# A change to a kernel

A Trainium2 kernel in Tile. Each change is traced through the code before it is run; then its result is given, and at the end why.

## The inputs

From the reference program:

~~~python
D_MODEL = 1024
BATCH = 1
SEQ = 512
DEPTH = 2
CHUNK = 64
EPS = 1e-6
GLA_HEADS = 4
GLA_DK = D_MODEL // 8
GLA_DV = D_MODEL // 4
GLA_RANK = 16
GLA_TAU = 16.0
MLSTM_HEADS = 4
MLSTM_DK = D_MODEL // 8
MLSTM_DV = D_MODEL // 4
MLSTM_CONV = 4
SSD_HEAD_DIM = 64
SSD_INNER = D_MODEL
SSD_HEADS = SSD_INNER // SSD_HEAD_DIM
SSD_GROUPS = 2
SSD_STATE = 128
SSD_CONV = 4
D_FF = 2816
FFN_CONV = 3
N_BRANCH = 3
GLA_QK = GLA_HEADS * GLA_DK
GLA_V = GLA_HEADS * GLA_DV
MLSTM_QK = MLSTM_HEADS * MLSTM_DK
MLSTM_V = MLSTM_HEADS * MLSTM_DV
SSD_BC = SSD_GROUPS * SSD_STATE
SSD_CONV_DIM = SSD_INNER + 2 * SSD_BC
IN_SIZES = (GLA_QK, GLA_QK, GLA_V, GLA_RANK, GLA_V, 2 * MLSTM_QK, MLSTM_V, MLSTM_HEADS, MLSTM_HEADS, MLSTM_V, SSD_INNER, SSD_CONV_DIM, SSD_HEADS, N_BRANCH * D_MODEL)
D_IN = sum(IN_SIZES)
SPLIT_POINTS = tuple(int(s) for s in np.cumsum(IN_SIZES)[:-1])
kernel_name = 'hybrid_gla_mlstm_ssd_convffn'
~~~

The reference program's inputs, by name, type and shape:

~~~text
x: float32 [1, 512, 1024]
norm_mix: float32 [2, 1024]
w_in: float32 [2, 1024, 11816]
gla_wa: float32 [2, 16, 512]
gla_ba: float32 [2, 512]
gla_norm: float32 [2, 1024]
mlstm_conv_w: float32 [2, 4, 1024]
mlstm_conv_b: float32 [2, 1024]
mlstm_bi: float32 [2, 4]
mlstm_bf: float32 [2, 4]
mlstm_norm: float32 [2, 1024]
ssd_conv_w: float32 [2, 4, 1536]
ssd_conv_b: float32 [2, 1536]
ssd_dt_bias: float32 [2, 16]
ssd_a_log: float32 [2, 16]
ssd_d: float32 [2, 16]
ssd_norm: float32 [2, 1024]
gate_b: float32 [2, 3072]
w_branch: float32 [2, 3, 1024, 1024]
w_out: float32 [2, 1024, 1024]
norm_ffn: float32 [2, 1024]
w_up: float32 [2, 1024, 5632]
ffn_conv_w: float32 [2, 3, 5632]
ffn_conv_b: float32 [2, 5632]
w_down: float32 [2, 2816, 1024]
norm_final: float32 [1024]
~~~

## The kernel

This version passes the check below.

~~~python
from contextlib import ExitStack
import numpy as np
import concourse.bass as bass
import concourse.tile as tile
from concourse import mybir
from concourse._compat import with_exitstack
F32 = mybir.dt.float32
F32R = mybir.dt.float32r
I32 = mybir.dt.int32
AF = mybir.ActivationFunctionType
ALU = mybir.AluOpType
PSUM = bass.MemoryType.PSUM
DRAM = bass.MemoryType.DRAM
P = 128
L = 2
D = 1024
T = 512
KT = D // P
NB = T // P
EPS = 1e-6
DFF = 2816
NFF = DFF // P
HALF = NFF // 2
BIG = -1.0e30
SIZES = dict(gq=512, gk=512, gv=1024, ga=16, gg=1024, mqk=1024, mv=1024, mi=4, mf=4, mo=1024, sz=1024, sxbc=1536,
             sdt=16, gates=3072)
OFF = {}
_o = 0
for _n, _s in SIZES.items():
    OFF[_n] = _o
    _o += _s
PAR = {}
_o = 0
for _n, _s in dict(nm=8, ba=4, gn=8, mn=8, dd=8, gb=24, mcw=32, mcb=8, scw=48, scb=12, sn=8, nf=8, fcw=132, fcb=44,
                   rb=1, al=1, nz=8).items():
    PAR[_n] = _o
    _o += _s
NPAR = _o
HLO, HHI = PAR["gn"], PAR["gb"] + 24
CST = dict(ident=0, ones=128, neg=256, tri=384, scan=512, sgn=1024, mrow=1025, srow=1026)
NCST = 1027
MIX = ["S"]
for _g in range(2):
    MIX += [("sxbc", 1024 + 128 * _g), ("sxbc", 1280 + 128 * _g)]
    MIX += [("sxbc", 512 * _g + 128 * _i) for _i in range(4)]
NSSD = len(MIX)
for _h in range(4):
    MIX += [("gq", 128 * _h), ("gk", 128 * _h), ("gv", 256 * _h), ("gv", 256 * _h + 128)]
for _g in range(2):
    MIX += [("sz", 512 * _g + 128 * _i) for _i in range(4)]
SSD_AHEAD = 2
for _i in range(4 + SSD_AHEAD - 1):
    if _i < 4:
        MIX += [("gates", 2048 + 256 * _i), ("gates", 2048 + 256 * _i + 128)]
    if _i >= SSD_AHEAD - 1:
        _j = _i - SSD_AHEAD + 1
        MIX += [("wb", 2, 256 * _j), ("wb", 2, 256 * _j + 128)]
for _h in range(4):
    MIX += [("mqk", 128 * _h), ("mqk", 512 + 128 * _h), ("mv", 256 * _h), ("mv", 256 * _h + 128)]
for _h in range(4):
    MIX += [("gg", 256 * _h), ("gg", 256 * _h + 128)]
for _i in range(4):
    MIX += [("gates", 256 * _i), ("gates", 256 * _i + 128)]
    MIX += [("wb", 0, 256 * _i), ("wb", 0, 256 * _i + 128)]
for _h in range(4):
    MIX += [("mo", 256 * _h), ("mo", 256 * _h + 128)]
for _i in range(4):
    MIX += [("gates", 1024 + 256 * _i), ("gates", 1024 + 256 * _i + 128)]
    MIX += [("wb", 1, 256 * _i), ("wb", 1, 256 * _i + 128)]
for _i in range(8):
    MIX += [("wo", 128 * _i)]
NMIX = len(MIX)
N8 = NMIX + 2 * NFF
FFN_UP = (list(range(HALF + 2)), list(range(HALF + 2, NFF)))
class Bg:
    def __init__(self):
        self.g = []
    def add(self, gen):
        self.g.append(gen)
    def tick(self):
        for gen in list(self.g):
            try:
                next(gen)
            except StopIteration:
                self.g.remove(gen)
    def drain(self, cond):
        n = 0
        while not cond():
            self.tick()
            n += 1
            assert n < 1000
        return n
class Blocks:
    def __init__(self, tiles):
        self.tiles = tiles
    def blk(self, b, cols):
        return self.tiles[b // 2][:, b % 2, cols]
class Kern:
    def __init__(self, ctx, tc, xT, w8, w11, par, wa, cst, out):
        self.tc, self.nc = tc, tc.nc
        nc = self.nc
        self.out = out
        self.w8, self.w11 = w8, w11
        pool = lambda name, bufs, **k: ctx.enter_context(tc.tile_pool(name=name, bufs=bufs, **k))
        self.pc = pool("pc", 1)
        self.ph = pool("ph", 1)
        self.pw = pool("pw", 2)
        self.pt = pool("pt", T_BUFS)
        self.ps = pool("ps", 1)
        self.pacc = pool("pacc", 4, space=PSUM)
        self.pm = pool("pm", 4, space=PSUM)
        self.pd = pool("pd", 2, space=DRAM)
        self.n = 0
        self.dq = nc.sync
        self.wide = False
        self.cst = self.pc.tile([P, NCST], F32, name="cst")
        self.cst_in, self.par_in = cst, par
        c = self.cst
        self.ident = c[:, 0:128]
        self.ones = c[:, 128:256]
        self.neg4 = c[:, 256:384].unsqueeze(1).to_broadcast([P, NB, P])
        self.scanmask = c[:, 512:1024]
        self.sgn = c[:, CST["sgn"]:CST["sgn"] + 1]
        self.mrow = c[:, CST["mrow"]:CST["mrow"] + 1]
        self.srow = c[:, CST["srow"]:CST["srow"] + 1]
        self.tri4f = c[:, 384:512].unsqueeze(1).to_broadcast([P, NB, P])
        self.tri4 = c[:, 384:512].bitcast(I32).unsqueeze(1).to_broadcast([P, NB, P])
        self.wa_in = wa
        self.pars = []
        for l in range(L):
            self.pars.append(self.pc.tile([P, NPAR], F32, name=f"par{l}"))
        self.par = self.pars[0]
        self.h = [None] * KT
        self.xT = xT
        self.kept = xT
        self.sct = [self.pc.tile([P, NB, P], F32, name=f"sct{i}") for i in range(2)]
        for s in self.sct:
            nc.gpsimd.memset(s, 0.0)
        self.nsct = 0
        self.bg = Bg()
        self.chunks = []
        for l in range(L):
            i = 0
            while i < NMIX:
                n = 1 if i == NSSD - 1 else 2
                self.chunks.append((0, l * N8 + i, KT, n))
                i += n
            for half in range(2):
                for i in FFN_UP[half]:
                    self.chunks.append((0, l * N8 + NMIX + 2 * i, KT, 2))
                for i in range(KT):
                    self.chunks.append((1, (l * 2 + half) * KT + i, HALF, 1))
        self.cc = 0
        self.raw_q = []
        self.load_at = [0, 0]
        self.prep_at = [0, 0]
        self.split = {}
    def t(self, name="t", shape=(P, T), dt=F32):
        self.n += 1
        return self.pt.tile(list(shape), dt, tag="t", name=f"{name}_{self.n}")
    def small(self, shape, name, bufs=2):
        self.n += 1
        return self.ps.tile(list(shape), F32, tag=name, name=f"{name}_{self.n}", bufs=bufs)
    def acc(self):
        self.n += 1
        if self.wide and self.n % 2:
            return self.mps()
        return self.pacc.tile([P, T], F32, tag="acc", name=f"acc_{self.n}")
    def mps(self):
        self.n += 1
        return self.pm.tile([P, T], F32, tag="m", name=f"m_{self.n}")
    def col(self, name, i=0):
        o = PAR[name] + i
        return self.par[:, o:o + 1]
    def act(self, out, in_, func=AF.Copy, bias=0.0, scale=1.0):
        return self.nc.scalar.activation(out, in_, func, bias=bias, scale=scale)
    def tt(self, out, a, b, op):
        return self.nc.vector.tensor_tensor(out, a, b, op=op)
    def mul(self, out, a, b):
        return self.tt(out, a, b, ALU.mult)
    def stt(self, out, a, s, b, op0, op1):
        return self.nc.vector.scalar_tensor_tensor(out, a, s, b, op0=op0, op1=op1)
    def mm(self, out, lhsT, rhs, start=True, stop=True):
        return self.nc.tensor.matmul(out, lhsT, rhs, start=start, stop=stop)
    def transpose(self, out, x):
        return self.nc.tensor.transpose(out, x, self.ident)
    def pair(self, name):
        return (self.t(name + "h", dt=F32R), self.t(name + "l", dt=F32R))
    def split_tile(self, y, name="y"):
        hi, lo = self.pair(name)
        self.act(hi, y)
        self.tt(lo, y, hi.bitcast(F32), ALU.subtract)
        return hi, lo
    def load(self):
        c, j = self.load_at
        if c >= len(self.chunks):
            return
        src, idx, nk, n = self.chunks[c]
        self.n += 1
        raw = self.pw.tile([P, nk * P], F32, tag="raw", name=f"raw_{self.n}", bufs=RAW_BUFS)
        w = self.w8 if src == 0 else self.w11
        self.nc.sync.dma_start(raw, w[idx + j])
        self.raw_q.append(raw)
        self.load_at = [c, j + 1] if j + 1 < n else [c + 1, 0]
    def start(self):
        nc = self.nc
        nc.sync.dma_start(self.pars[0], self.par_in[0])
        half = KT // 2
        raws = []
        for j in range(2):
            self.n += 1
            raws.append(self.pw.tile([P, KT * P], F32, tag="raw", name=f"raw_{self.n}", bufs=RAW_BUFS))
        self.n += 1
        wh, wl = (self.pw.tile([P, KT, 2 * P], F32R, tag=t, name=f"{t}_{self.n}", bufs=W_BUFS) for t in ("wh", "wl"))
        self.split[0] = (wh, wl)
        for i in range(KT):
            self.h[i] = self.t("h")
        for k in range(2):
            ks = slice(k * half, (k + 1) * half)
            cs = slice(k * half * P, (k + 1) * half * P)
            nc.sync.dma_start(self.h[k * half], self.xT[:, k * half, :])
            for j in range(2):
                nc.sync.dma_start(raws[j][:, cs], self.w8[j][:, cs])
            for i in range(k * half + 1, (k + 1) * half):
                nc.sync.dma_start(self.h[i], self.xT[:, i, :])
        nc.sync.dma_start(self.cst, self.cst_in)
        for k in range(2):
            ks = slice(k * half, (k + 1) * half)
            cs = slice(k * half * P, (k + 1) * half * P)
            for j in range(2):
                r = raws[j][:, cs].rearrange("p (k c) -> p k c", c=P)
                o = slice(j * P, (j + 1) * P)
                self.act(wh[:, ks, o], r)
                self.tt(wl[:, ks, o], r, wh[:, ks, o].bitcast(F32), ALU.subtract)
            for i in range(k * half, (k + 1) * half):
                self.norm_tile(i)
                self.h[i] = None
        self.load_at, self.prep_at = [1, 0], [1, 0]
        self.load()
        nc.sync.dma_start(self.pars[1], self.par_in[1])
        for _ in range(RAW_BUFS - 1):
            self.load()
    def prep(self):
        with self.tc.high_priority(PREP_PRIO):
            self.prep_()
    def prep_(self):
        c, j = self.prep_at
        if c >= len(self.chunks):
            return
        if not self.raw_q:
            self.load()
        src, idx, nk, n = self.chunks[c]
        raw = self.raw_q.pop(0)
        if j == 0:
            self.n += 1
            self.split[c] = (
                self.pw.tile([P, nk, n * P], F32R, tag="wh", name=f"wh_{self.n}", bufs=W_BUFS),
                self.pw.tile([P, nk, n * P], F32R, tag="wl", name=f"wl_{self.n}", bufs=W_BUFS))
        wh, wl = self.split[c]
        wh, wl = wh[:, :, j * P:(j + 1) * P], wl[:, :, j * P:(j + 1) * P]
        r = raw.rearrange("p (k c) -> p k c", c=P)
        self.act(wh, r)
        self.tt(wl, r, wh.bitcast(F32), ALU.subtract)
        self.load()
        self.prep_at = [c, j + 1] if j + 1 < n else [c + 1, 0]
    def take(self):
        while self.prep_at[0] <= self.cc:
            self.prep()
        w = self.split.pop(self.cc)
        self.cc += 1
        return w
    def ahead(self):
        if self.prep_at[0] <= self.cc:
            self.prep()
    def after_unit(self):
        self.ahead()
        self.bg.tick()
    def first(self, out, ps):
        with self.tc.high_priority(EV_PRIO):
            self.mul(out, ps, self.rstd)
    def prods(self, ps, w, xs, cols, ks, first, last):
        wh, wl = w
        for k in ks:
            xh, xl = xs[k]
            for a, b in ((wh, xh), (wh, xl), (wl, xh)):
                self.mm(ps, a[:, k, cols], b, start=(k == first and a is wh and b is xh),
                        stop=(k == last and a is wl))
    def units(self, xs, evacs, boundary=False, mid=None):
        nk = len(xs)
        ws = [self.take()]
        n = ws[0][0].shape[2] // P
        if boundary and n == 1 and len(evacs) > 1:
            ws.append(self.take())
        cols = [(ws[0], slice(i * P, (i + 1) * P)) for i in range(n)]
        if len(ws) > 1:
            cols.append((ws[1], slice(0, P)))
        if boundary and len(cols) == 2:
            pss = [self.acc(), self.acc()]
            half = nk - 1 if mid else nk // 2
            plan = [(0, range(nk - 1)), (1, range(half)), (0, [nk - 1]), (1, range(half, nk))]
            for i, ks in plan:
                if mid is not None and i == 0 and len(ks) == 1:
                    with self.tc.high_priority(MID_PRIO):
                        mid[0]()
                self.prods(pss[i], cols[i][0], xs, cols[i][1], ks, 0, nk - 1)
                if mid is None and i == 0 and len(ks) == 1:
                    evacs[0](pss[0])
                    self.after_unit()
            if mid is not None:
                with self.tc.high_priority(MID_PRIO):
                    mid[1]()
                evacs[0](pss[0])
                self.after_unit()
            evacs[1](pss[1])
            self.after_unit()
        else:
            for (w, cs), ev in zip(cols, evacs):
                ps = self.acc()
                self.prods(ps, w, xs, cs, range(nk), 0, nk - 1)
                ev(ps)
                self.after_unit()
    def units_tok(self, xs, evac):
        wh, wl = self.take()
        for half in range(2):
            ps = self.acc()
            for b2 in range(2):
                b = 2 * half + b2
                o = ps[:, b2 * 256:(b2 + 1) * 256]
                for k in range(KT):
                    xh, xl = xs[k]
                    for a, w in ((xh, wh), (xl, wh), (xh, wl)):
                        self.mm(o, a[:, b * P:(b + 1) * P], w[:, k, :],
                                start=(k == 0 and a is xh and w is wh), stop=(k == KT - 1 and w is wl))
            evac(half, ps)
            self.after_unit()
    def norm_begin(self, par, gname):
        self.sq = None
        self.u = []
        self.gcol = par[:, PAR[gname]:PAR[gname] + KT]
    def norm_tile(self, i, keep=None):
        hi, lo = (self.ph.tile([P, T], F32R, name=f"u{c}{i}_{self.n}", tag=f"u{c}{i}") for c in "hl")
        self.n += 1
        g = self.gcol[:, i:i + 1]
        self.act(hi, self.h[i], AF.Copy, scale=g)
        self.stt(lo, self.h[i], g, hi.bitcast(F32), ALU.mult, ALU.subtract)
        self.u.append((hi, lo))
        self.square_tile(i)
        if keep is not None:
            self.nc.sync.dma_start(keep[:, i, :], self.h[i])
    def square_tile(self, i):
        q = self.t("sq")
        self.act(q, self.h[i], AF.Square)
        if self.sq is not None:
            self.tt(q, q, self.sq, ALU.add)
        self.sq = q
    def norm_end(self):
        ps = self.mps()
        self.colsum(ps, 0, self.sq)
        x, rc, s = (self.small([P, NB], n) for n in ("nx", "rcol", "nt"))
        self.nc.vector.tensor_scalar(x, ps[:, 0:NB], 1.0 / D, EPS, op0=ALU.mult, op1=ALU.add)
        self.rsqrt(rc, x, s)
        self.rcol = rc
        self.sq = None
    def norm_rows_of_cols(self):
        self.rstd = self.t("rstd")
        self.act(self.rstd, self.rows_of_cols(self.rcol))
    def rsqrt(self, y, x, s=None):
        self.nc.vector.tensor_scalar(y.bitcast(I32), x.bitcast(I32), -0.5, float(0x5F3759DF), op0=ALU.mult, op1=ALU.add)
        if s is None:
            s = self.t("nt")[:x.shape[0]]
        for _ in range(3):
            self.mul(s, x, y)
            self.stt(s, s, -0.5, y, ALU.mult, ALU.mult)
            self.stt(y, s, 1.5, y, ALU.add, ALU.mult)
    def conv(self, ps, taps, wname, wi, nt, bname, bi):
        x = self.t("cx")
        self.first(x, ps)
        c = self.t("cc")
        self.act(c, x, AF.Identity, bias=self.col(bname, bi), scale=self.col(wname, (taps - 1) * nt + wi))
        for j in range(1, taps):
            self.stt(c[:, j:], x[:, :T - j], self.col(wname, (taps - 1 - j) * nt + wi), c[:, j:], ALU.mult, ALU.add)
        return c, x
    def silu2(self, c, th=None):
        th = self.t("th") if th is None else th
        self.act(th, c, AF.Tanh, scale=0.5)
        self.stt(c, th, 1.0, c, ALU.add, ALU.mult)
        return c
    def bcast(self, row, parts=P, out=None, cols=slice(0, T)):
        o = self.t("bc") if out is None else out
        self.dq.dma_start(o, row.partition_broadcast(parts))
        return o
    def rows(self, ps):
        nc = self.nc
        blk = lambda b: slice(b * P, (b + 1) * P)
        sm = self.t("sm")
        self.first(sm, ps)
        self.sm = sm
        rbs = self.small([P, 2], "rbs")
        self.mul(rbs[:, 0:1], self.col("rb"), self.sgn)
        mcol = self.small([P, 1], "mcol")
        zs = self.t("zs")
        self.act(zs, sm, AF.Identity, bias=rbs[:, 0:1], scale=self.sgn)
        la = self.ph.tile([P, 5, T], F32, tag="la", name=f"la_{self.n}")
        self.n += 1
        ag, ab = [la[:, h] for h in range(4)], la[:, 4]
        self.act(ab, zs, AF.Abs)
        zg = []
        yield
        for h in range(4):
            p2 = self.mps()
            self.mm(p2, self.wa[:, h * P:(h + 1) * P], sm)
            z = self.t("zg")
            self.act(z, p2, AF.Identity, bias=self.col("ba", h))
            self.act(ag[h], p2, AF.Abs, bias=self.col("ba", h))
            zg.append(z)
            if h == 1:
                yield
        yield
        self.act(la, la, AF.Exp, scale=-1.0)
        ex = self.small([P, 1], "ex")
        self.act(ex, self.col("al"), AF.Exp)
        self.mul(mcol, ex, self.mrow)
        u = self.t("u1")
        nc.vector.tensor_scalar(u, ab, 1.0, None, op0=ALU.add)
        d1 = self.t("d1")
        self.stt(d1, u, -1.0, ab, ALU.add, ALU.subtract)
        self.act(la, la, AF.Ln, bias=1.0)
        for _ in range(RY1):
            yield
        self.tt(u, ab, d1, ALU.subtract)
        sp = d1
        self.stt(sp, zs, 0.0, u, ALU.max, ALU.add)
        lf = u
        self.act(lf, sp, AF.Copy, scale=mcol[:, 0:1])
        bt = self.t("bt")
        nc.vector.tensor_tensor_scan(bt, self.scanmask, lf, 0.0, op0=ALU.mult, op1=ALU.add)
        q = slice(96, 128)
        ig = self.t("ig")
        self.act(ig[q], zs[64:96], AF.Copy)
        m = self.t("mm")
        nc.vector.tensor_tensor_scan(m[q], lf[q], ig[q], 0.0, op0=ALU.add, op1=ALU.max)
        ra, rb = self.t("ra"), self.t("rb")
        self.act(ra, bt, AF.Copy, scale=-1.0)
        self.tt(ra[q], ig[q], bt[q], ALU.subtract)
        r1 = self.t("r1")
        self.tt(r1[q], bt[q], m[q], ALU.subtract)
        for _ in range(RY2):
            yield
        eb = self.t("eb")
        s = slice(32, 64)
        self.act(eb[s], bt[s], AF.Exp)
        si = ig
        self.act(si[q, blk(0)], r1[q, blk(0)], AF.Exp)
        for b in range(1, NB):
            self.act(si[q, blk(b)], r1[q, blk(b)], AF.Exp, bias=m[q, b * P - 1:b * P])
        em = lf
        self.act(em[q], m[q], AF.Exp, scale=-1.0)
        self.act(rb, sp, AF.Copy, scale=self.srow)
        for b in range(NB):
            self.act(rb[q, blk(b)], ra[q, blk(b)], AF.Exp, bias=r1[q, b * P + P - 1:b * P + P])
        wd = ab
        for b in range(NB):
            self.act(wd[s, blk(b)], bt[s, blk(b)], AF.Exp, scale=-1.0, bias=bt[s, b * P + P - 1:b * P + P])
        self.mul(wd[s], wd[s], rb[s])
        self.act(rb[64:96], wd[s], AF.Copy)
        el = self.small([P, NB], "el")
        self.act(el[s], eb[s, P - 1::P], AF.Copy)
        dr = self.pd.tile([64, T], F32, name=f"dr_{self.n}", tag="dr")
        de = self.pd.tile([16, NB], F32, name=f"de_{self.n}", tag="de")
        self.n += 1
        g = self.dq
        g.dma_start(dr[16:32], bt[32:48])
        g.dma_start(dr[32:48], eb[32:48])
        g.dma_start(de, el[32:48])
        g.dma_start(dr[0:4], r1[96:100])
        g.dma_start(dr[4:8], si[96:100])
        g.dma_start(dr[8:12], em[96:100])
        self.dr = dr
        self.elb = self.small([P, 16, NB], "elb", 1)
        g.dma_start(self.elb, de.partition_broadcast(P))
        yield
        self.ca, self.cb = self.small([P, NB, P], "ca", 1), self.small([P, NB, P], "cb", 1)
        for src, dst in ((ra, self.ca), (rb, self.cb)):
            p2 = self.mps()
            for b in range(NB):
                self.transpose(p2[:, blk(b)], src[:, blk(b)])
            self.act(dst, p2.rearrange("p (b c) -> p b c", b=NB))
        self.rows_ready = True
        yield
        for h in range(4):
            self.stt(zg[h], zg[h], 0.0, ag[h], ALU.min, ALU.subtract)
            bb = ag[h]
            nc.vector.tensor_tensor_scan(bb, self.scanmask, zg[h], 0.0, op0=ALU.mult, op1=ALU.add)
            self.gb[h] = bb
            if h % 2:
                yield
    def gla_head(self, h, rsum):
        nc = self.nc
        blk = lambda b: slice(b * P, (b + 1) * P)
        while self.gb[h] is None:
            yield
        B, qs, ks, v = self.gb[h], self.gq[h], self.gk[h], self.gv[h]
        nb = self.small([P, 3, NB], "gnb")
        nc.vector.tensor_scalar(nb[:, 0], B[:, 63::P], -1.0 / 16, None, op0=ALU.mult)
        nc.vector.tensor_scalar(nb[:, 1], B[:, 63::P], 1.0 / 16, None, op0=ALU.mult)
        nc.vector.tensor_scalar(nb[:, 2], B[:, P - 1::P], 1.0 / 16, None, op0=ALU.mult)
        eq, ek, es, e2 = (self.t("ge") for _ in range(4))
        for b in range(NB):
            self.act(eq[:, blk(b)], B[:, blk(b)], AF.Exp, scale=1.0 / 16, bias=nb[:, 0, b:b + 1])
            self.act(ek[:, blk(b)], B[:, blk(b)], AF.Exp, scale=-1.0 / 16, bias=nb[:, 1, b:b + 1])
        yield
        for b in range(NB - 1):
            self.act(es[:, blk(b)], B[:, blk(b)], AF.Exp, scale=-1.0 / 16, bias=nb[:, 2, b:b + 1])
        self.act(e2[:, P:], B[:, P:], AF.Exp, scale=1.0 / 16)
        dec = self.small([P, NB], "gdec")
        self.act(dec[:, 1:], e2[:, 2 * P - 1::P], AF.Copy)
        self.gb[h] = None
        self.mul(eq, eq, qs)
        self.mul(ek, ek, ks)
        self.tt(es[:, :3 * P], es[:, :3 * P], ks[:, :3 * P], ALU.mult)
        self.tt(e2[:, P:], e2[:, P:], qs[:, P:], ALU.mult)
        yield
        p1, p2 = self.mps(), self.mps()
        for b in range(NB):
            self.mm(p1[:, blk(b)], ek[:, blk(b)], eq[:, blk(b)])
        for b in range(NB - 1):
            self.transpose(p2[:, blk(b)], es[:, blk(b)])
        sct = self.sct[self.nsct % 2]
        self.nsct += 1
        nc.vector.copy_predicated(sct, self.tri4, p1.rearrange("p (b c) -> p b c", b=NB))
        kt = self.t("kt")
        self.act(kt[:, :3 * P], p2[:, :3 * P])
        yield
        p1, p2 = self.mps(), self.mps()
        self.mm(p1[:, 0:256], kt[:, blk(0)], v.blk(0, slice(0, 256)))
        self.mm(p1[:, 256:512], kt[:, blk(1)], v.blk(1, slice(0, 256)))
        self.mm(p2[:, 0:256], kt[:, blk(2)], v.blk(2, slice(0, 256)))
        S = [None] + [self.small([P, 258], "st", 6) for _ in range(3)]
        self.act(S[1][:, :256], p1[:, 0:256])
        self.stt(S[2][:, :256], S[1][:, :256], dec[:, 1:2], p1[:, 256:512], ALU.mult, ALU.add)
        self.stt(S[3][:, :256], S[2][:, :256], dec[:, 2:3], p2[:, 0:256], ALU.mult, ALU.add)
        yield
        og = yield from self.mix_out(h, v, sct, S, e2, "gn", rsum)
        self.og[h] = og
    def mix_out(self, h, v, sc, S, qd, gname, rsum):
        blk = lambda b: slice(b * P, (b + 1) * P)
        og, sqs = [], []
        for j in range(2):
            po = self.mps()
            vc = slice(j * P, (j + 1) * P)
            for b in range(NB):
                self.mm(po[:, blk(b)], v.blk(b, vc), sc[:, b, :], stop=(b == 0))
                if b:
                    self.mm(po[:, blk(b)], S[b][:, vc], qd[:, blk(b)], start=False)
            o, q = self.t("og"), self.t("sqo")
            self.act(q, po, AF.Square)
            self.act(o, po, AF.Copy, scale=self.halfp(gname, 2 * h + j))
            og.append(o)
            sqs.append(q)
            if j == 0:
                yield
        self.tt(sqs[0], sqs[0], sqs[1], ALU.add)
        for _ in range(MOY):
            yield
        pr = self.mps()
        q = slice(32 * h, 32 * h + 32)
        self.mm(pr[q], self.ones[:, :32], sqs[0])
        self.act(rsum[q], pr[q])
        return og
    def halfp(self, name, i):
        o = PAR[name] - HLO + i
        return self.hpar[:, o:o + 1]
    def mlstm_head(self, h, rsum, rden):
        nc = self.nc
        blk = lambda b: slice(b * P, (b + 1) * P)
        q2, k2, v = self.mq[h], self.mk[h], self.mv[h]
        R1, SI = self.bcast(self.dr[h:h + 1]), self.bcast(self.dr[4 + h:5 + h])
        yield
        const = 0.25 * 128.0 ** -0.5
        self.tt(R1.rearrange("p (b c) -> p b c", b=NB), R1.rearrange("p (b c) -> p b c", b=NB), self.neg4, ALU.add)
        yield
        p1, p2 = self.mps(), self.mps()
        for b in range(NB):
            self.mm(p1[:, blk(b)], k2[:, blk(b)], q2[:, blk(b)])
        for b in range(NB - 1):
            self.transpose(p2[:, blk(b)], k2[:, blk(b)])
        kt = self.t("kt")
        for b in range(NB - 1):
            self.act(kt[:, blk(b)], p2[:, blk(b)], AF.Copy, scale=self.cb[:, b, 96 + h:97 + h])
        for b in range(NB):
            self.act(R1[:, blk(b)], R1[:, blk(b)], AF.Exp, bias=self.ca[:, b, 96 + h:97 + h])
        wt = R1
        self.stt(wt, p1, const, R1, ALU.mult, ALU.mult)
        dec = self.small([P, NB], "gdec")
        self.act(dec[:, 1:], SI[:, 2 * P - 1::P], AF.Copy)
        self.stt(SI[:, P:], q2[:, P:], const, SI[:, P:], ALU.mult, ALU.mult)
        yield
        S = [None] + [self.small([P, 258], "st", 6) for _ in range(3)]
        for b in range(NB - 1):
            p1 = self.mps()
            self.mm(p1[:, :258], kt[:, blk(b)], v.blk(b, slice(0, 258)))
            if b == 0:
                self.act(S[1], p1[:, :258])
            else:
                self.stt(S[b + 1], S[b], dec[:, b:b + 1], p1[:, :258], ALU.mult, ALU.add)
        yield
        q = slice(32 * h, 32 * h + 32)
        pr = self.mps()
        rd = pr[q]
        for b in range(NB):
            self.mm(rd[:, blk(b)], self.ones[:, :32], wt[:, blk(b)], stop=(b == 0))
            if b:
                self.mm(rd[:, blk(b)], S[b][:, 256:257].to_broadcast([P, 32]), SI[:, blk(b)], start=False)
        self.act(rden[q], rd, AF.Abs)
        og = yield from self.mix_out(h, v, wt.rearrange("p (b c) -> p b c", b=NB), S, SI, "mn", rsum)
        self.og2[h] = og
    def norm_rows(self, rsum, nh, width, eps, den=None, rden=None):
        r = slice(0, 32 * nh)
        x = self.t("rx")
        if den is None:
            self.nc.vector.tensor_scalar(x[r], rsum[r], 1.0 / width, eps, op0=ALU.mult, op1=ALU.add)
        else:
            d = self.t("rd")
            self.tt(d, rden, den, ALU.max)
            self.nc.vector.tensor_scalar(d, d, 1.0e18, None, op0=ALU.min)
            self.stt(d, d, eps, d, ALU.mult, ALU.mult)
            self.stt(x, rsum, 1.0 / width, d, ALU.mult, ALU.add)
        yield
        y = self.t("ry")
        self.rsqrt(y[r], x[r])
        dn = self.pd.tile([4, T], F32, name=f"dn_{self.n}", tag="dn")
        self.n += 1
        for i in range(nh):
            self.dq.dma_start(dn[i:i + 1], y[32 * i:32 * i + 1])
        yield
        self.rr = []
        for i in range(nh):
            self.rr.append(self.bcast(dn[i:i + 1]))
    def colsum(self, ps, o, q):
        for b in range(NB):
            self.mm(ps[:, o + b:o + b + 1], q[:, b * P:(b + 1) * P], self.ones[:, 0:1])
    def rows_of_cols(self, y):
        ps = self.mps()
        for b in range(NB):
            self.mm(ps[:, b * P:(b + 1) * P], y[:, b:b + 1].to_broadcast([P, P]), self.ident)
        return ps
    def ssd_group(self, g):
        nc = self.nc
        blk = lambda b: slice(b * P, (b + 1) * P)
        while not self.rows_ready or self.sc[g] is None:
            yield
        B2, C2 = self.sb[g], self.sc[g]
        ca, cb, dr = self.ca, self.cb, self.dr
        p1, p2 = self.mps(), self.mps()
        for b in range(NB):
            self.mm(p1[:, blk(b)], B2[:, blk(b)], C2[:, blk(b)])
        for b in range(NB - 1):
            self.transpose(p2[:, blk(b)], B2[:, blk(b)])
        cbt = self.t("cbt")
        bt = self.t("btk")
        self.mul(cbt.rearrange("p (b c) -> p b c", b=NB), p1.rearrange("p (b c) -> p b c", b=NB), self.tri4f)
        self.act(bt[:, :3 * P], p2[:, :3 * P])
        self.sb[g] = None
        yield
        xw = [self.t("xw") for _ in range(NB - 1)]
        xd = []
        for i in range(4):
            while self.sx[4 * g + i] is None:
                yield
            x2 = self.sx[4 * g + i]
            p1 = self.mps()
            for b in range(NB):
                self.transpose(p1[:, blk(b)], x2[:, blk(b)])
            xt = self.t("xd")
            j = 8 * g + 2 * i
            for b in range(NB):
                src = p1[:, blk(b)].rearrange("p (h c) -> p h c", h=2)
                w = cb[:, b, 32 + j:34 + j].unsqueeze(2).to_broadcast([P, 2, 64])
                self.mul(xt[:, blk(b)].rearrange("p (h c) -> p h c", h=2), src, w)
                if b < NB - 1:
                    w = cb[:, b, 64 + j:66 + j].unsqueeze(2).to_broadcast([P, 2, 64])
                    self.mul(xw[b][:, i * P:(i + 1) * P].rearrange("p (h c) -> p h c", h=2), src, w)
            xd.append(xt)
            yield
        S = [None]
        for b in range(NB - 1):
            p1 = self.mps()
            self.mm(p1, bt[:, blk(b)], xw[b])
            s = self.t("ss")
            if b == 0:
                self.act(s, p1)
            else:
                w = self.elb[:, 8 * g:8 * g + 8, b:b + 1].to_broadcast([P, 8, 64])
                self.mul(s.rearrange("p (h c) -> p h c", h=8), S[b].rearrange("p (h c) -> p h c", h=8), w)
                self.tt(s, s, p1, ALU.add)
            S.append(s)
        yield
        r4 = lambda a: a.rearrange("p (b c) -> p b c", b=NB)
        def mixes(i):
            r = []
            for jj in range(2):
                hd = 8 * g + 2 * i + jj
                e = self.bcast(dr[16 + hd:17 + hd])
                for b in range(NB):
                    nc.vector.tensor_scalar(e[:, blk(b)], e[:, blk(b)], ca[:, b, 32 + hd:33 + hd], 0.0, op0=ALU.add,
                                            op1=ALU.min)
                self.act(e, e, AF.Exp)
                self.mul(e, e, cbt)
                r.append(e)
            hd = 8 * g + 2 * i
            e2 = self.t("eb2")
            self.dq.dma_start(e2[0:64], dr[32 + hd:33 + hd].partition_broadcast(64))
            self.dq.dma_start(e2[64:128], dr[33 + hd:34 + hd].partition_broadcast(64))
            return r + [e2]
        q = []
        for i in range(4 + SSD_LEAD):
            if i < 4:
                q.append(mixes(i))
                yield
            i -= SSD_LEAD
            if i < 0:
                continue
            m0, m1, e2 = q.pop(0)
            p1, p2 = self.mps(), self.mps()
            for b in range(NB):
                for jj, m in enumerate((m0, m1)):
                    self.mm(p1[64 * jj:64 * jj + 64, blk(b)], xd[i][:, b * P + 64 * jj:b * P + 64 * jj + 64],
                            m[:, blk(b)])
            for b in range(1, NB):
                self.mm(p2[:, blk(b)], S[b][:, i * P:(i + 1) * P], C2[:, blk(b)])
            y = self.t("y")
            self.stt(y, self.sx[4 * g + i], self.halfp("dd", 4 * g + i), p1, ALU.mult, ALU.add)
            self.tt(e2[:, P:], e2[:, P:], p2[:, P:], ALU.mult)
            self.tt(y[:, P:], y[:, P:], e2[:, P:], ALU.add)
            self.sx[4 * g + i] = None
            self.sy[4 * g + i] = y
            yield
    def layer(self, l):
        nc = self.nc
        bg = self.bg
        self.par = self.pars[l]
        self.wa = self.pc.tile([P, T], F32, name=f"wa{l}", tag="wa", bufs=1)
        self.dq.dma_start(self.wa, self.wa_in[l])
        self.hpar = self.pc.tile([P, HHI - HLO], F32, name=f"hpar{l}", tag="hpar", bufs=2)
        nc.vector.tensor_scalar(self.hpar, self.par[:, HLO:HHI], 0.5, None, op0=ALU.mult)
        self.rows_ready = False
        self.gb = [None] * 4
        self.gq, self.gk, self.gv = [None] * 4, [None] * 4, [None] * 4
        self.mq, self.mk, self.mv = [None] * 4, [None] * 4, [None] * 4
        self.og, self.og2 = [None] * 4, [None] * 4
        self.sb, self.sc, self.sx, self.sy = [None] * 2, [None] * 2, [None] * 8, [None] * 8
        self.zacc = [None] * 8
        full = lambda xs: all(x is not None for x in xs)
        u = self.u
        def evx(i, store, j):
            def ev(ps):
                store[j] = self.silu2(*self.conv(ps, 4, "scw", i, 12, "scb", i))
            return ev
        evs = [lambda ps: bg.add(self.rows(ps))]
        for g in range(2):
            evs += [evx(8 + g, self.sb, g), evx(10 + g, self.sc, g)]
            evs += [evx(4 * g + i, self.sx, 4 * g + i) for i in range(4)]
        bg.add(self.ssd_group(0))
        bg.add(self.ssd_group(1))
        for i in range(0, NSSD, 2):
            self.wide = i < WIDE
            self.units(u, evs[i:i + 2], boundary=(i == 0), mid=(self.norm_end, self.norm_rows_of_cols))
        for h in range(4):
            def evq(ps):
                self.gq[h] = self.t("gq")
                with self.tc.high_priority(EV_PRIO):
                    self.stt(self.gq[h], ps, 128.0 ** -0.5, self.rstd, ALU.mult, ALU.mult)
            def evk(ps):
                self.gk[h] = self.t("gk")
                self.first(self.gk[h], ps)
            self.units(u, [evq, evk])
            self.gv[h] = Blocks([self.t("v", (P, 2, 258)) for _ in range(2)])
            self.units_tok(u, lambda half, ps: self.evac_tok(half, ps, self.gv[h]))
        bg.drain(lambda: full(self.sy))
        rsum_g = self.t("rsg")
        bg.add(self.stagger([self.gla_head(h, rsum_g) for h in range(4)], GLA_LAG))
        sqs, ready, ys, done_s = [None, None], [], [], []
        def fin_s(g):
            while g not in ready:
                yield
            for _ in range(SQY):
                yield
            ps = self.mps()
            self.colsum(ps, 0, sqs[g])
            var, r = self.small([P, NB], "svar"), self.small([P, NB], "sr")
            nc.vector.tensor_scalar(var, ps[:, 0:NB], 1.0 / 512, 4 * EPS, op0=ALU.mult, op1=ALU.add)
            with self.tc.high_priority(EV_PRIO):
                self.rsqrt(r, var, self.small([P, NB], "srt"))
            yield
            rr = self.rows_of_cols(r)
            for j in range(4 * g, 4 * g + 4):
                y = self.sy[j]
                self.stt(y, y, self.col("sn", j), rr, ALU.mult, ALU.mult)
                ys.append(self.split_tile(y))
                self.sy[j] = None
                if j % 2:
                    yield
            if g == 1:
                done_s.append(ys)
        bg.add(fin_s(0))
        bg.add(fin_s(1))
        for g in range(2):
            for i in range(2):
                def evz(ps, j):
                    s = self.t("sz")
                    self.first(s, ps)
                    s = self.silu2(s)
                    y = self.sy[j]
                    self.mul(y, y, s)
                    q = self.t("sq")
                    self.act(q, y, AF.Square)
                    if sqs[g] is not None:
                        self.tt(q, q, sqs[g], ALU.add)
                    sqs[g] = q
                    if j % 4 == 3:
                        ready.append(g)
                j = 4 * g + 2 * i
                self.units(u, [lambda ps: evz(ps, j), lambda ps: evz(ps, j + 1)])
        self.branch(u, 2, done_s, 0, SSD_AHEAD)
        for h in range(4):
            def evm(ps, i, store):
                store[h] = self.silu2(*self.conv(ps, 4, "mcw", i, 8, "mcb", i))
            self.units(u, [lambda ps: evm(ps, h, self.mq), lambda ps: evm(ps, 4 + h, self.mk)])
            self.mv[h] = Blocks([self.t("v", (P, 2, 258)) for _ in range(2)])
            for x in self.mv[h].tiles:
                nc.gpsimd.memset(x[:, :, 256:258], 1.0)
            self.units_tok(u, lambda half, ps: self.evac_tok(half, ps, self.mv[h]))
        bg.drain(lambda: full(self.og))
        done_g = []
        gg = {}
        def fin_g():
            yield from self.norm_rows(rsum_g, 4, 256, EPS)
            rr = self.rr
            yield
            ys = []
            for j in range(8):
                o = self.og[j // 2][j % 2]
                self.mul(o, o, rr[j // 2])
                while j not in gg:
                    yield
                self.tt(o, o, gg.pop(j), ALU.mult)
                ys.append(self.split_tile(o))
                if j % 2:
                    yield
            done_g.append(ys)
        bg.add(fin_g())
        for h in range(4):
            def evg(ps, j):
                s = self.t("gg")
                self.first(s, ps)
                gg[j] = self.silu2(s)
            self.units(u, [lambda ps: evg(ps, 2 * h), lambda ps: evg(ps, 2 * h + 1)])
        bg.drain(lambda: bool(done_g))
        rden, rsum_m = self.t("rden"), self.t("rsm")
        bg.add(self.stagger([self.mlstm_head(h, rsum_m, rden) for h in range(4)], MLS_LAG))
        self.branch(u, 0, done_g, 1)
        bg.drain(lambda: full(self.og2))
        emq = self.t("emq")
        for h in range(4):
            self.dq.dma_start(emq[32 * h:32 * h + 32], self.dr[8 + h:9 + h].partition_broadcast(32))
        done_m = []
        mo = {}
        def fin_m():
            yield from self.norm_rows(rsum_m, 4, 256, EPS, den=emq, rden=rden)
            rr = self.rr
            yield
            ys = []
            for j in range(8):
                o = self.og2[j // 2][j % 2]
                self.mul(o, o, rr[j // 2])
                while j not in mo:
                    yield
                self.stt(o, mo.pop(j), 1.0, o, ALU.add, ALU.mult)
                ys.append(self.split_tile(o))
                if j % 2:
                    yield
            done_m.append(ys)
        bg.add(fin_m())
        for h in range(4):
            def evo(ps, j):
                s = self.t("mo")
                self.first(s, ps)
                self.act(s, s, AF.Tanh, scale=0.5)
                mo[j] = s
            self.units(u, [lambda ps: evo(ps, 2 * h), lambda ps: evo(ps, 2 * h + 1)])
        self.branch(u, 1, done_m, 2)
        merged = self.merged
        self.norm_begin(self.par, "nf")
        self.load_h()
        def evw(ps, i):
            self.stt(self.h[i], ps, 0.5, self.h[i], ALU.mult, ALU.add)
            self.norm_tile(i)
        for i in range(4):
            self.units(merged, [lambda ps: evw(ps, 2 * i), lambda ps: evw(ps, 2 * i + 1)], boundary=(i == 0))
        self.ffn(l)
    def stagger(self, gens, n):
        for g in gens:
            self.bg.add(g)
            for _ in range(n):
                yield
    def evac_tok(self, half, ps, v):
        for b2 in range(2):
            b = 2 * half + b2
            with self.tc.high_priority(EV_PRIO):
                self.act(v.blk(b, slice(0, 256)), ps[:, b2 * 256:(b2 + 1) * 256], AF.Copy,
                         scale=self.rcol[:, b:b + 1])
    def branch(self, u, k, done, stage, ahead=1):
        if stage == 2:
            self.merged = []
        G = {}
        def evg(ps, j):
            s = self.t("G")
            self.first(s, ps)
            self.act(s, s, AF.Tanh, scale=0.5, bias=self.halfp("gb", 8 * k + j))
            G[j] = s
        def evz(ps, j):
            g = G.pop(j)
            self.stt(g, g, 1.0, ps, ALU.add, ALU.mult)
            if stage == 0:
                self.zacc[j] = g
            else:
                z = self.zacc[j]
                self.tt(z, z, g, ALU.add)
                if stage == 2:
                    self.merged.append(self.split_tile(z))
                    self.zacc[j] = None
        for i in range(3 + ahead):
            if i < 4:
                self.units(u, [lambda ps: evg(ps, 2 * i), lambda ps: evg(ps, 2 * i + 1)])
            j = i - ahead + 1
            if j >= 0:
                self.bg.drain(lambda: bool(done))
                self.units(done[0], [lambda ps: evz(ps, 2 * j), lambda ps: evz(ps, 2 * j + 1)], boundary=(j == 0))
    def ffn(self, l):
        u = self.u
        last = l == L - 1
        self.wide = True
        hidden = []
        for half in range(2):
            for i in FFN_UP[half]:
                cs = []
                def evg(ps):
                    cs.append(self.silu2(*self.conv(ps, 3, "fcw", i, 44, "fcb", i)))
                def evv(ps):
                    c, _ = self.conv(ps, 3, "fcw", NFF + i, 44, "fcb", NFF + i)
                    self.tt(c, c, cs[0], ALU.mult)
                    hidden.append(self.split_tile(c, "a"))
                self.units(u, [evg, evv], boundary=(i == 0), mid=(self.norm_end, self.norm_rows_of_cols))
            acts = hidden[half * HALF:(half + 1) * HALF]
            if half == 1:
                if last:
                    self.sq = None
                else:
                    self.norm_begin(self.pars[l + 1], "nm")
                    self.kept = self.pd.tile([P, KT, T], F32, name=f"kept{l}", tag="kept", bufs=1)
            def evd(ps, i):
                self.stt(self.h[i], ps, 0.5, self.h[i], ALU.mult, ALU.add)
                if half == 1:
                    if last:
                        self.square_tile(i)
                    else:
                        self.norm_tile(i, self.kept)
                        self.h[i] = None
            for i in range(0, KT, 2):
                if i == 0 and half == 1:
                    self.units(acts, [lambda ps: evd(ps, 0), lambda ps: evd(ps, 1)], boundary=True)
                else:
                    self.units(acts, [lambda ps: evd(ps, i)])
                    if last and half == 1 and i + 1 == KT - 1:
                        self.finish(acts)
                    else:
                        self.units(acts, [lambda ps: evd(ps, i + 1)])
    def finish(self, xs):
        nc = self.nc
        w = self.take()
        sums, i, nk, hb = self.sq, KT - 1, len(xs), NB // 2
        pss = [self.acc(), self.acc()]
        stats = [self.mps(), self.mps()]
        cs = [slice(0, T // 2), slice(T // 2, T)]
        q = self.t("sq")
        sub = lambda x, c: tuple(tuple(a[:, c] for a in y) for y in x)
        def stat(s):
            with self.tc.high_priority(300):
                self.stt(self.h[i][:, cs[s]], pss[s][:, :T // 2], 0.5, self.h[i][:, cs[s]], ALU.mult, ALU.add)
            self.act(q[:, cs[s]], self.h[i][:, cs[s]], AF.Square)
            for b in range(hb):
                bs = slice((s * hb + b) * P, (s * hb + b + 1) * P)
                self.mm(stats[s][:, b:b + 1], sums[:, bs], self.ones[:, 0:1], stop=False)
                ins = self.mm(stats[s][:, b:b + 1], q[:, bs], self.ones[:, 0:1], start=False)
            return ins
        def norm(s):
            x, r, t = (self.small([P, hb], n) for n in ("nx", "rcol", "nt"))
            ps = self.mps()
            with self.tc.high_priority(300):
                nc.vector.tensor_scalar(x, stats[s][:, 0:hb], 1.0 / D, EPS, op0=ALU.mult, op1=ALU.add)
                self.rsqrt(r, x, t)
                for b in range(hb):
                    self.mm(ps[:, b * P:(b + 1) * P], r[:, b:b + 1].to_broadcast([P, P]), self.ident)
            for j in range(KT):
                if j % 2 == 0:
                    o = self.t("out", (P, 2, T // 2))
                self.stt(o[:, j % 2], self.h[j][:, cs[s]], self.col("nz", j), ps[:, :T // 2], ALU.mult, ALU.mult)
                if j % 2:
                    nc.sync.dma_start(self.out[:, j - 1:j + 1, cs[s]], o)
        self.prods(pss[0][:, :T // 2], w, sub(xs, cs[0]), slice(0, P), range(nk), 0, nk - 1)
        self.prods(pss[1][:, :T // 2], w, sub(xs, cs[1]), slice(0, P), range(nk // 2), 0, nk - 1)
        ins = stat(0)
        with self.tc.issue_after(ins.ins):
            self.prods(pss[1][:, :T // 2], w, sub(xs, cs[1]), slice(0, P), range(nk // 2, nk), 0, nk - 1)
        norm(0)
        stat(1)
        norm(1)
    def load_h(self):
        for i in range(KT):
            self.h[i] = self.t("h")
            self.nc.sync.dma_start(self.h[i], self.kept[:, i, :])
    def run(self):
        nc = self.nc
        self.norm_begin(self.pars[0], "nm")
        for _ in range(WARM):
            self.mm(self.mps(), self.sct[0][:, 0], self.sct[0].rearrange("p b c -> p (b c)"))
        self.start()
        for l in range(L):
            self.layer(l)
T_BUFS = 42
RAW_BUFS = 4
W_BUFS = 2
GLA_LAG = 2
MLS_LAG = 3
MOY = 2
SSD_LEAD = 1
WIDE = 2
MID_PRIO = 600
WARM = 3
SQY = 1
RY1 = 3
RY2 = 3
PREP_PRIO = 300
EV_PRIO = 300
@with_exitstack
def hybrid_trunk(ctx, tc, xT, w8, w11, par, wa, cst, out):
    k = Kern(ctx, tc, xT, w8, w11, par, wa, cst, out)
    k.run()
def _tiles(w):
    kk, c = w.shape
    return w.reshape(kk // P, P, c // P, P).transpose(2, 1, 0, 3).reshape(c // P, P, kk)
def _cols(v):
    return v.reshape(-1, P).T
def _layout(a):
    f = np.float32
    w8, w11, par, wa = [], [], [], []
    for l in range(L):
        win = a["w_in"][l]
        wt = {}
        for n in ("sxbc", "gq", "gk", "gv", "sz", "gates", "mqk", "mv", "gg", "mo"):
            wt[n] = _tiles(win[:, OFF[n]:OFF[n] + SIZES[n]])
        part = lambda n: win[:, OFF[n]:OFF[n] + SIZES[n]]
        z = lambda n: np.zeros((D, n), f)
        small = np.concatenate([part("ga"), z(16), part("sdt"), z(16), part("mi"), z(28), part("mf"), z(28)], axis=1)
        wb = [_tiles(a["w_branch"][l, k]) for k in range(3)]
        wo = _tiles(a["w_out"][l])
        for m in MIX:
            if m == "S":
                w8.append(_tiles(small)[0])
            elif m[0] == "wb":
                w8.append(wb[m[1]][m[2] // P])
            elif m[0] == "wo":
                w8.append(wo[m[1] // P])
            else:
                w8.append(wt[m[0]][m[1] // P])
        up = _tiles(a["w_up"][l])
        for i in range(NFF):
            w8 += [up[i], up[NFF + i]]
        for half in range(2):
            w11 += list(_tiles(a["w_down"][l, half * HALF * P:(half + 1) * HALF * P]))
        rb = np.concatenate([np.zeros(32, f), a["ssd_dt_bias"][l], np.zeros(16, f), a["mlstm_bi"][l], np.zeros(28, f),
                             a["mlstm_bf"][l], np.zeros(28, f)])
        al = np.concatenate([np.zeros(32, f), a["ssd_a_log"][l], np.zeros(80, f)])
        q = dict(nm=a["norm_mix"][l], ba=a["gla_ba"][l], gn=a["gla_norm"][l], mn=a["mlstm_norm"][l],
                 dd=np.repeat(a["ssd_d"][l], 64), gb=a["gate_b"][l], mcw=a["mlstm_conv_w"][l],
                 mcb=a["mlstm_conv_b"][l], scw=a["ssd_conv_w"][l], scb=a["ssd_conv_b"][l], sn=a["ssd_norm"][l],
                 nf=a["norm_ffn"][l], fcw=a["ffn_conv_w"][l], fcb=a["ffn_conv_b"][l], rb=rb, al=al, nz=a["norm_final"])
        par.append(np.concatenate([_cols(q[n]) for n in PAR], axis=1))
        wa.append(np.concatenate([a["gla_wa"][l], np.zeros((P - 16, T), f)], axis=0))
    cst = np.zeros((P, NCST), f)
    i = np.arange(P)
    cst[:, 0:128] = np.eye(P)
    cst[:, 128:256] = 1.0
    cst[:, 256:384] = np.where(i[:, None] > i[None, :], BIG, 0.0)
    cst[:, 384:512] = i[:, None] <= i[None, :]
    cst[:, 512:1024] = np.arange(T) % P != 0
    cst[:, CST["sgn"]] = 1.0
    cst[96:100, CST["sgn"]] = -1.0
    cst[32:48, CST["mrow"]] = -1.0
    cst[96:100, CST["mrow"]] = -1.0
    cst[32:48, CST["srow"]] = 0.125
    x = a["x"][0].T.reshape(KT, P, T).transpose(1, 0, 2)
    arrays = dict(xT=x, w8=np.stack(w8), w11=np.stack(w11), par=np.stack(par), wa=np.stack(wa), cst=cst)
    return {k: np.ascontiguousarray(v) for k, v in arrays.items()}
def kernel(**inputs):
    import concourse.bacc as _bacc
    import concourse.tile as _tile
    from concourse import mybir as _mybir
    from concourse.bass_utils import run_bass_kernel_spmd as _run
    arrays = _layout({k: np.asarray(v) for k, v in inputs.items()})
    nc = _bacc.Bacc("TRN2", target_bir_lowering=False, num_devices=1)
    args = [nc.dram_tensor(f"in_{k}", v.shape, _mybir.dt.from_np(v.dtype), kind="ExternalInput").ap()
            for k, v in arrays.items()]
    out = nc.dram_tensor("out_0", (P, KT, T), F32, kind="ExternalOutput").ap()
    with _tile.TileContext(nc, schedule_with_timeline_sim=True) as tc:
        hybrid_trunk(tc, *args, out)
    r = _run(nc, [{f"in_{k}": v for k, v in arrays.items()}], core_ids=[0])
    y = r.results[0]["out_0"]
    return y.transpose(1, 0, 2).reshape(D, T).T[None]
~~~

## The check

Each version is built for the chip and then run in the instruction-level simulator with its race detector on. The run must end, and the outputs must be finite and agree with the reference within bounds. A version can fail by a data race, a semaphore race, a deadlock, NaN or inf, wrong values, a read of memory that it has not written, or a refusal by the build. The simulator fills memory that was never written with NaN and refuses most reads of bytes that still belong to an earlier tile. Tile gives a tile its slot at its first write; tiles of one tag take their slots in the order in which the code first writes them, while other ready work may be reordered; a deadlock over slots is found when the kernel is built.

## Change 1, to the kernel above

~~~diff
--- before.py
+++ after.py
@@ -106,6 +106,7 @@
         self.ph = pool("ph", 1)
         self.pw = pool("pw", 2)
         self.pt = pool("pt", T_BUFS)
+        self.pv = pool("pv", V_BUFS)
         self.ps = pool("ps", 1)
         self.pacc = pool("pacc", 4, space=PSUM)
         self.pm = pool("pm", 4, space=PSUM)
@@ -158,6 +159,9 @@
     def t(self, name="t", shape=(P, T), dt=F32):
         self.n += 1
         return self.pt.tile(list(shape), dt, tag="t", name=f"{name}_{self.n}")
+    def tv(self, name, shape=(P, T)):
+        self.n += 1
+        return self.pv.tile(list(shape), F32, tag="v", name=f"{name}_{self.n}")
     def small(self, shape, name, bufs=2):
         self.n += 1
         return self.ps.tile(list(shape), F32, tag=name, name=f"{name}_{self.n}", bufs=bufs)
@@ -214,7 +218,7 @@
         wh, wl = (self.pw.tile([P, KT, 2 * P], F32R, tag=t, name=f"{t}_{self.n}", bufs=W_BUFS) for t in ("wh", "wl"))
         self.split[0] = (wh, wl)
         for i in range(KT):
-            self.h[i] = self.t("h")
+            self.h[i] = self.tv("h")
         for k in range(2):
             ks = slice(k * half, (k + 1) * half)
             cs = slice(k * half * P, (k + 1) * half * P)
@@ -774,7 +778,7 @@
                 self.gk[h] = self.t("gk")
                 self.first(self.gk[h], ps)
             self.units(u, [evq, evk])
-            self.gv[h] = Blocks([self.t("v", (P, 2, 258)) for _ in range(2)])
+            self.gv[h] = Blocks([self.tv("v", (P, 2, 258)) for _ in range(2)])
             self.units_tok(u, lambda half, ps: self.evac_tok(half, ps, self.gv[h]))
         bg.drain(lambda: full(self.sy))
         rsum_g = self.t("rsg")
@@ -826,7 +830,7 @@
             def evm(ps, i, store):
                 store[h] = self.silu2(*self.conv(ps, 4, "mcw", i, 8, "mcb", i))
             self.units(u, [lambda ps: evm(ps, h, self.mq), lambda ps: evm(ps, 4 + h, self.mk)])
-            self.mv[h] = Blocks([self.t("v", (P, 2, 258)) for _ in range(2)])
+            self.mv[h] = Blocks([self.tv("v", (P, 2, 258)) for _ in range(2)])
             for x in self.mv[h].tiles:
                 nc.gpsimd.memset(x[:, :, 256:258], 1.0)
             self.units_tok(u, lambda half, ps: self.evac_tok(half, ps, self.mv[h]))
@@ -1017,7 +1021,7 @@
         norm(1)
     def load_h(self):
         for i in range(KT):
-            self.h[i] = self.t("h")
+            self.h[i] = self.tv("h")
             self.nc.sync.dma_start(self.h[i], self.kept[:, i, :])
     def run(self):
         nc = self.nc
@@ -1027,7 +1031,8 @@
         self.start()
         for l in range(L):
             self.layer(l)
-T_BUFS = 42
+T_BUFS = 34
+V_BUFS = 8
 RAW_BUFS = 4
 W_BUFS = 2
 GLA_LAG = 2
~~~

### Trace

1. The hunks in order.
- `__init__` adds an SBUF pool `pv` with `V_BUFS` slots.
- `tv()` allocates from `pv`, tag "v", F32.
- `start()` moves the eight `h` tiles to "v".
- `self.gv` moves eight [P,2,258] tiles to "v".
- `self.mv` does the same, and its gpsimd memset of columns 256:258 is the first write.
- `load_h()` moves eight `h` tiles to "v".
- The constants change: `T_BUFS` 42 to 34, and `V_BUFS = 8`.

2. Space and operands. Tag "t" held 42 slots of 2080 bytes. Now it holds 34 of at most 2048 bytes, and "v" holds 8 of 2080, so the total does not grow. The same instructions touch the moved tiles, in SBUF and F32. `V_BUFS` and `self.pv` are read only after both are bound.

3. Does "v" ever need a ninth slot? `h` in `start()` dies in `norm_tile`, before any `gv` write. After `bg.add(self.stagger(... GLA_LAG))`, head 0 starts at tick 2, and head h at 2+2h. `mix_out` makes its last `v.blk` read at step 6, so head 3 finishes with `gv` at tick 13. The sz units give 8 ticks and `branch(u, 2, ...)` 16 more, so `mv` comes after that. `load_h` follows `bg.drain(lambda: full(self.og2))`. Eight slots are enough.

4. Is 34 enough for "t"? Where `h` or `v` held eight live tiles, the old tag also left 34. The difference lies where fewer than eight of them are live. Branch 2 at i=3 holds `og` 8, `rsum_g` 1, `rstd` 1, `ys` 16, and `G` plus `zacc` 8, which is 34. That fits exactly.

5. `fin_g`. The base is `og` 8, `rstd` 1, `zacc` 8, `mq`+`mk` 8 = 25. At the fourth gate unit there are `rr` 4, three waiting `gg`, the new `s` and its `th`: 25+4+3+2 = 34. Each later o-to-pair step also reaches 34 and falls back. It closes, with no slot over.

6. Branch 0 with the mLSTM heads. On entry "t" holds `zacc` 8, `ys` 16, `rstd` 1, `mq` 4 and `mk` 4 = 33, leaving one slot. With eight `mv` tiles the old tag held 41 of 42, so both versions live on releases by reordered work. The order of first writes, from the ticks with `MLS_LAG = 3`, is: G0, G1, R1 and SI of head 0 (tick 2), kt of head 0 (tick 4), G2, R1 and SI of head 1 (tick 5), G3, `rden`, then `q`, `o` of head 0 j=0 (tick 6), then `q`, `o` of j=1 and kt of head 1 (tick 7).

7. Granting every reordering that the data allows:
- G0 fills the last slot. `evz(0)` frees it for G1, and `evz(1)` frees that for R1 of head 0.
- Head 0's scores and transposes go to PSUM only, so `k2` dies and SI gets its slot. `self.stt(SI[:, P:], q2[:, P:], ...)` then frees `q2` for kt, which dies after the S matmuls. G2 takes that place.
- The matmuls of `pr` and both `po` use three of the four "m" slots and need no "t" tile, so R1 and SI of head 0 die. R1 and SI of head 1 take the two places.
- `evz(2)` frees G2 for G3, and `evz(3)` frees G3 for `rden`.
- With `rden` written, `pr` leaves "m". Head 1's scores and transposes free its `k2`, which goes to `q` of j=0. Head 1's SI update frees its `q2`, which goes to `o` of j=0.

8. The count now: `zacc` 8, `ys` 16, `rstd` 1, `mq`/`mk` of heads 2 and 3 = 4, together 29. With R1 and SI of head 1, `rden`, `q` and `o` it is 34, so "t" is full. The next first write is `self.act(q, po, AF.Square)` for j=1. Which live tile can die without it?
- `q` of j=0 is read by `self.tt(sqs[0], sqs[0], sqs[1], ALU.add)` and later, and these need the new `q`. `o` waits for `fin_m`.
- R1 and SI of head 1 are read by its `mix_out`, which needs S, which needs kt of head 1, a later "t" write.
- `mk` of head 2 needs scores in "m" that come after head 1's S products, whose operand is that same kt.
- `ys` is read by every wb column through j=7. The acc tiles of G4 and G5 cannot be evacuated, since G4 and G5 are later "t" writes. With wb 4 and 5 they fill the four acc slots, so wb 6 and 7 never run.
- `rstd` is read by G4 to G7. `zacc` lasts into stage 2, and `rden` into `norm_rows`.
None can die.

9. Does this argument also condemn the passing code? There, at the same place, the two `mv` tiles of head 0 are released once both `po` products and the S products have run. They belong to "t", so `q` and `o` of j=1 get them, and the `tt` goes on to free one `q`. Each later head returns two more. After the change those slots go back to "v", where nothing may use them until `load_h`. The two counts therefore part exactly here.

10. Remaining places. In branch 1 the last columns hold `ys` 16, merged 12 to 14, two z and the G tiles, 33 at most. `finish` works with `h` in "v" and at most 32 "t" tiles: the eleven pairs of `xs`, the square sums, `q` and eight `out` tiles. Neither adds a fault.

11. Forecast: no new unordered access or unwritten read appears. The "t" tag of 34 slots runs out in layer 0, in branch 0, at the second `q` of mLSTM head 0, in a closed cycle of slot waits that the build should report as a deadlock. The remaining doubt is the length of the hand count.

Verdict before the run: it deadlocks (chance of passing: 9 in 100).

### Result

The version deadlocked.

~~~text
DeadlockException: Deadlock detected!
Tile h_853_6066 (needed by I-6067, InstDMACopy from kernel.py::1025) is waiting for a slot of tag 'v' of pool 'pv' (bufs=8); all of that tag's slots are held by h_851_6062, h_852_6064, v_504_3481, v_505_3482, v_520_3675, v_521_3676, v_536_3869, v_537_3870.
Tile sqo_647_4644 (needed by I-4645, InstActivation from kernel.py::180) is waiting for a slot of tag 't' of pool 'pt' (bufs=34); all of that tag's slots are held by G_386_2559, G_404_2649, G_418_2720, G_435_2791, G_450_2913, G_455_2950, G_463_3044, G_467_3078, bc_633_4544, bc_634_4546, cc_513_3624, cc_518_3664, cc_529_3818, cc_534_3858, og_640_4597, rden_603_4340, rstd_43_265, sqo_641_4598, yh_569_4154, yh_571_4160, yh_578_4202, yh_580_4208, yh_586_4248, yh_588_4254, yh_595_4296, yh_601_4336, yl_570_4155, yl_572_4161, yl_579_4203, yl_581_4209, yl_587_4249, yl_589_4255, yl_596_4297, yl_602_433 [cut]
Tile acc_699_4946 (needed by I-4947, InstMatmult from kernel.py::188) is waiting for a slot of tag 'acc' of pool 'pacc' (bufs=4); all of that tag's slots are held by acc_662_4716, acc_671_4775, acc_681_4841, acc_692_4890.
Tile wh_720_5085 (needed by I-5087, InstActivation from kernel.py::180) is waiting for a slot of tag 'wh' of pool 'pw' (bufs=2); all of that tag's slots are held by wh_682_4868, wh_701_4974.
Tile raw_721_5089 (needed by I-5090, InstDMACopy from kernel.py::206) is waiting for a slot of tag 'raw' of pool 'pw' (bufs=4); all of that tag's slots are held by raw_683_4872, raw_693_4919, raw_702_4978, raw_712_5044.
If the tiles on a line above must be live at the same time, raise bufs= for their tag or give some of them another tag.
  line 1120, in kernel: with _tile.TileContext(nc, schedule_with_timeline_sim=True) as tc:
~~~

## Trying a fix

Step 8 found this: `sqo_647` is its second `q`, waiting behind `og_640`, `sqo_641` and `rden_603` among 34 "t" slots, the printed list being cut. Head 0's dead `mv` slots must serve mLSTM outputs, so `mix_out` should allocate those `o` tiles from "v".

~~~diff
--- before.py
+++ after.py
@@ -557,5 +557,6 @@
                 if b:
                     self.mm(po[:, blk(b)], S[b][:, vc], qd[:, blk(b)], start=False)
-            o, q = self.t("og"), self.t("sqo")
+            o = self.tv("og") if gname == "mn" else self.t("og")
+            q = self.t("sqo")
             self.act(q, po, AF.Square)
             self.act(o, po, AF.Copy, scale=self.halfp(gname, 2 * h + j))
~~~

Each head's two `mv` tiles die after PSUM work, and its two `o` tiles take their slots; "v" stays at eight. "t" then holds 33 before the second `q`. Later heads reach 34 and fall back. The risk is `fin_m`, whose pairs no longer inherit `og2` slots: `ys` 16, `zacc` 8 and `rstd` leave nine. `load_h` follows the last `og2` use, and no space is added. The remaining doubt is this long count. Chance of passing: 86 in 100.

The patched version passed the check.

The run confirms that 34 "t" slots and eight "v" slots now suffice in both layers; the patched version was not run on a chip. It does not confirm each count in the forecast. The patch cures the fault and keeps the split. It gives up some overlap: all eight "v" slots hold `mv` tiles on entry, so head 0's first mLSTM `o` must wait until one of that head's `mv` tiles is released, and each later `o` must likewise wait for a released `mv` slot. The GLA `og` tiles stay in "t".

## Why change 1 failed

The rule comes from the check's text: first writes of one tag keep code order, and a tile waits until a slot of its own tag is free. Before the change the `mv` tiles and the mLSTM outputs shared tag "t", so each head's dead `mv` tiles gave its outputs two slots. With outputs and `mv` tiles in different tags, those freed slots could not reach the write that waited.

On a chip. The build stops while the instructions are being ordered, so no program exists and nothing reaches a chip.

The trace in hindsight. The forecast was right. Step 5 is false in one detail that does not change its end: the o-to-pair steps for `j` 1, 3 and 5 reach 33 and not 34, since `self.mul(o, o, rr[j // 2])` is there the last read of an `rr` tile. Step 8 decided it: its count matches the message, and the next write that it names is the one that waits. Step 9 named the difference from the passing code, and the "v" line bears it out, with two h tiles in the places of head 0's `mv`. The patched version bears it out too: with the mLSTM outputs drawing on those places, 34 "t" slots are enough. The result settles the doubt over "the length of the hand count" as far as the second `q`.

To carry over. When one tag's slots are split between two tags of the same total, recount the old tag at each place where fewer moved tiles are live than the slots that went with them. Slots that they used to hand on no longer return to it, so a first write kept in code order can wait for ever.
